# A change to a kernel

A Trainium2 kernel in Tile for eight cores. Each change is traced through the code before it is run; then its result is given, and at the end why.

## The inputs

From the reference program:

~~~python
D_MODEL = 1024
BATCH = 1
SEQ = 256
DEPTH = 2
HEAD_DIM = 64
ROT_DIM = HEAD_DIM // 4
ROPE_THETA = 500000.0
DIL_GROUPS = ((128, 1), (512, 4), (2048, 16))
HEADS_PER_DIL_GROUP = 2
N_HEADS_A = len(DIL_GROUPS) * HEADS_PER_DIL_GROUP
N_HEADS_B = 6
N_HEADS_M = 4
MOBA_BLOCK = 256
MOBA_TOPK = 3
MOBA_Q_CHUNK = 32
N_MEM = 256
D_FF = 4 * D_MODEL
N_BRANCH = 3
WIDTH_A = N_HEADS_A * HEAD_DIM
WIDTH_A_OUT = HEADS_PER_DIL_GROUP * HEAD_DIM
WIDTH_B = N_HEADS_B * HEAD_DIM
WIDTH_M = N_HEADS_M * HEAD_DIM
D_IN = 3 * WIDTH_A + 3 * WIDTH_B + WIDTH_M + N_BRANCH * D_MODEL
RMS_EPS = 1e-6
NEG_INF = -1e30
kernel_name = 'hybrid_dilated_moba_memory_block'
_drawn_inputs = setup_float32
def setup_float32(seed: int = 0) -> dict:
    key = jax.random.key(0)
    ks = jax.random.split(key, 16)
    def nrm(k, shape, fan_in):
        return jax.random.normal(k, shape, jnp.float32) * (fan_in ** -0.5)
    def gain(k, shape):
        return 1.0 + 0.05 * jax.random.normal(k, shape, jnp.float32)
    return {
        'x': jax.random.normal(ks[0], (BATCH, SEQ, D_MODEL), jnp.float32),
        'mem': jax.random.normal(ks[1], (BATCH, N_MEM, D_MODEL), jnp.float32),
        'norm_mix': gain(ks[2], (DEPTH, D_MODEL)),
        'w_in': nrm(ks[3], (DEPTH, D_MODEL, D_IN), D_MODEL),
        'w_proj_a': nrm(ks[4], (DEPTH, WIDTH_A_OUT, D_MODEL), WIDTH_A_OUT),
        'w_proj_b': nrm(ks[5], (DEPTH, WIDTH_B, D_MODEL), WIDTH_B),
        'w_proj_m': nrm(ks[6], (DEPTH, WIDTH_M, D_MODEL), WIDTH_M),
        'w_out': nrm(ks[7], (DEPTH, D_MODEL, D_MODEL), D_MODEL),
        'norm_mem': gain(ks[8], (DEPTH, D_MODEL)),
        'w_mem_kv': nrm(ks[9], (DEPTH, D_MODEL, 2 * WIDTH_M), D_MODEL),
        'norm_mlp': gain(ks[10], (DEPTH, D_MODEL)),
        'w_up': nrm(ks[11], (DEPTH, D_MODEL, D_FF), D_MODEL),
        'w_down': nrm(ks[12], (DEPTH, D_FF, D_MODEL), D_FF),
        'norm_final': gain(ks[13], (D_MODEL,)),
    }
def setup_float32(seed=0):
    import zlib
    import numpy as np
    out = dict(_drawn_inputs(seed))
    spreads = {}
    factors = {'norm_mix': 2.978, 'norm_mem': 8.0}
    for name, (base, spread) in spreads.items():
        noise = np.random.default_rng([zlib.crc32(name.encode()), seed]).standard_normal(out[name].shape)
        drawn = base * np.exp(spread * noise) if base else spread * noise
        out[name] = jnp.asarray(drawn.astype(out[name].dtype))
    for name, factor in factors.items():
        out[name] = (out[name] * factor).astype(out[name].dtype)
    return out
def setup_inputs():
    return {k: jnp.asarray(v).astype(jnp.bfloat16) for k, v in setup_float32(0).items()}
~~~

## The kernel

This version passes the check below. Lines that stand in the diff are not repeated here, as marked.

~~~python
import numpy as np
import ml_dtypes
from concourse import mybir
import concourse.bass as bass
from contextlib import ExitStack
F32 = mybir.dt.float32
BF = mybir.dt.bfloat16
ALU = mybir.AluOpType
ACTF = mybir.ActivationFunctionType
AX = mybir.AxisListType
G8 = [list(range(8))]
CORES = ("core_a", "core_b", "hbm")
def input_shard_spec():
    return {
        "w_up": (None, None, CORES),
        "w_down": (None, CORES, None),
    }
def _tables():
    alltok = np.arange(256)
    inv = 1.0 / (500000.0 ** (np.arange(0, 16, 2, dtype=np.float64) / 16))
    ang = alltok[None, :].astype(np.float64) * inv[:, None]
    cos, sin = np.cos(ang), np.sin(ang)
    C = np.ones((64, 256))
    S = np.zeros((64, 256))
    C[0:8], C[8:16] = cos, cos
    S[0:8], S[8:16] = -sin, sin
    one, zero = np.ones((64, 256)), np.zeros((64, 256))
    rope = np.zeros((8, 128, 2, 256))
    mask = np.zeros((8, 128, 2, 2, 256))
    flag = np.zeros((8, 128, 4))
    q, k = alltok[:, None], alltok[None, :]
    causal = k <= q
    gm = [causal & (q - k <= 128), causal & ((q - k) % 4 == 0), causal & ((q - k) % 16 == 0)]
    for c in range(8):
        f0 = 1.0 if c < 4 else 0.0
        c1, s1 = (C, S) if c < 4 else (one, zero)
        rope[c, :, 0], rope[c, :, 1] = np.concatenate([C, c1]), np.concatenate([S, s1])
        m0 = gm[c // 2] if c < 6 else causal
        m1 = causal if c < 4 else np.ones_like(causal)
        for u, m in enumerate((m0, m1)):
            mask[c, :, u, :, :] = np.where(m, 0.0, -1e30).reshape(128, 2, 256)
        flag[c, :, 0], flag[c, :, 1] = f0, 1.0 - f0
        flag[c, :64, 2], flag[c, 64:, 2] = 1.0, f0
        flag[c, 64:, 3] = 1.0 - f0
    bf = ml_dtypes.bfloat16
    sel = (np.arange(128)[:, None] % 32 == np.arange(128)[None, :] % 32)
    gsel = np.zeros((16, 4, 128))
# ... lines 48 to 53 stand in the diff
def kernel(tc, ins, outs):
    nc = tc.nc
    gsel_np, rope_np, mask_np, flag_np, id_np, sel_np = _tables()
    dram = dict(gsel=nc.inline_tensor(gsel_np, "t_gsel"), rope=nc.inline_tensor(rope_np, "t_rope"),
# ... lines 58 to 64 stand in the diff
        _emit(tc, ins, outs, dram, cp, wk, ps)
def _emit(tc, ins, outs, dram, cp, wk, ps):
    nc = tc.nc
    PE, DV, AC, PL, SP = nc.tensor, nc.vector, nc.scalar, nc.gpsimd, nc.sync
    x, mem, w_in = ins["x"], ins["mem"], ins["w_in"]
    def psum(shape, dt=F32):
        return ps.tile(shape, dt, tag="ps", name="psb")
    def mm(out, lhsT, rhs, start, stop, **kw):
        PE.matmul(out, lhsT=lhsT, rhs=rhs, start=start, stop=stop, skip_group_check=True, **kw)
    chain = []
    def load(out, in_, depth=3):
        d = SP.dma_start(out=out, in_=in_)
        if len(chain) >= depth:
            tc.add_manual_dep(d.ins, chain[-depth].ins.name, mybir.DependencyInfo(mybir.DependencyClass.Sync, mybir.DependencyReason.DATA),
                              reason="load window")
        chain.append(d)
    dummy = cp.tile([128, 1], F32, name="dummy")
    DV.memset(dummy[:], 0.0)
    AC.activation(dummy[:], dummy[:], ACTF.Exp)
    zw = cp.tile([128, 512], BF, name="zw")
    PL.memset(zw[:], 0.0)
    XA = cp.tile([128, 2, 1024], BF, name="XA", tag="tA")
    MA = cp.tile([128, 2, 1024], BF, name="MA", tag="tB")
    Xb0 = cp.tile([128, 256], BF, name="Xb0")
    ident = cp.tile([128, 128], BF, name="ident")
    sel = cp.tile([128, 128], F32, name="sel")
    flag = cp.tile([128, 4], F32, name="flag")
    GR = cp.tile([24, 128], BF, name="GR")
    GR2 = cp.tile([16, 256], BF, name="GR2")
    gsel = cp.tile([16, 4, 128], BF, name="gsel")
    mask = cp.tile([128, 2, 2, 256], BF, name="mask")
    rope = cp.tile([128, 2, 256], BF, name="rope")
    xv = x[0].rearrange("(i b) c -> i b c", b=2)
    mv = mem[0].rearrange("(i b) c -> i b c", b=2)
    AC.dma_start(out=ident[:], in_=dram["ident"][:, :])
    AC.dma_start(out=GR[0:8, :], in_=ins["norm_mix"][0].rearrange("(k c) -> k c", c=128))
    AC.dma_start(out=GR[8:24, :], in_=ins["norm_mem"][:, :].rearrange("l (k c) -> (l k) c", c=128))
    for q in range(2):
        load(XA[:, :, 512 * q:512 * q + 512], xv[:, :, 512 * q:512 * q + 512])
    load(MA[:, :, 0:512], mv[:, :, 0:512])
    pid = nc.partition_id()
    hi6 = (pid + 2) // 8
    hi4 = pid // 4
    c4 = pid % 4
    q0o = pid * 64 + hi6 * 1024
    q1o = pid * 64 + hi4 * 896 + 1152
    AC.dma_start(out=flag[:], in_=dram["flag"][bass.ds(pid * 128, 128), :])
    AC.dma_start(out=rope[:], in_=dram["rope"][bass.ds(pid * 128, 128), :])
    WU, WG, WM, WP, WO, WUP, WDN = [], [], [], [], [], [], []
    for l in range(2):
        wi = w_in[l].rearrange("(k p) c -> p k c", p=128)
        wu = cp.tile([128, 8, 384], BF, name=f"wu{l}")
        wm = cp.tile([128, 8, 3, 128], BF, name=f"wm{l}")
        DV.memset(wm[:, :, :, 0:64], 0.0)
        wmr = wk.tile([128, 8, 2, 64], BF, name="wmr", bufs=2)
        wmk = ins["w_mem_kv"][l].rearrange("(k p) c -> p k c", p=128)
        wuo = (q0o, q1o, q0o + 384, c4 * 64 + 1536, q0o + 768, c4 * 64 + 1920)
        def load_wu(i0, i1):
            for i in range(i0, i1):
                load(wu[:, :, 64 * i:64 * i + 64], wi[:, :, bass.ds(wuo[i], 64)])
        def load_wm(i):
            load(wmr[:, :, i, :], wmk[:, :, bass.ds(c4 * 64 + 256 * i, 64)])
        if l == 0:
            load_wu(0, 2)
            load(MA[:, :, 512:1024], mv[:, :, 512:1024])
            load_wm(0)
            load_wu(2, 4)
            load_wm(1)
            load_wu(4, 6)
            load(mask[:], dram["mask"][bass.ds(pid * 128, 128), :])
        else:
            load_wm(0)
            load_wm(1)
            load_wu(0, 6)
        if l == 0:
            SP.dma_start(out=GR2[0:4, :], in_=ins["norm_mix"][1].rearrange("(k c) -> k c", c=256))
            SP.dma_start(out=GR2[4:12, :], in_=ins["norm_mlp"][:, :].rearrange("l (k c) -> (l k) c", c=256))
            SP.dma_start(out=GR2[12:16, :], in_=ins["norm_final"].rearrange("(k c) -> k c", c=256))
            SP.dma_start(out=gsel[:], in_=dram["gsel"][:, :])
        wg = cp.tile([128, 8, 384], BF, name=f"wg{l}")
        for t in range(2):
            load(wg[:, 4 * t:4 * t + 4, :], wi[:, 4 * t:4 * t + 4, bass.ds(pid * 384 + 2560, 384)])
        wp = cp.tile([128, 6, 1024], BF, name=f"wp{l}", tag="wp")
        load(wp[:, 0, :], ins["w_proj_a"][l])
        for k in range(3):
            load(wp[:, 1 + k, :], ins["w_proj_b"][l][128 * k:128 * k + 128, :])
        for k in range(2):
            load(wp[:, 4 + k, :], ins["w_proj_m"][l][128 * k:128 * k + 128, :])
        if l == 0:
            xs = x[0][bass.ds(pid * 32, 32), :].rearrange("(p b) (j f) -> j b p f", b=2, j=4)
            for q in range(8):
                SP.dma_start(out=Xb0[16 * q:16 * q + 16, :], in_=xs[q // 2, q % 2])
            SP.dma_start(out=sel[:], in_=dram["sel"][:, :])
        wo = cp.tile([128, 4, 2, 1024], BF, name=f"wo{l}", tag="wo")
        wod = ins["w_out"][l].rearrange("(h r j f) c -> r f j h c", h=2, r=4, j=4, f=32)
        for h in range(2):
            for r in range(4):
                load(wo[32 * r:32 * r + 32, :, h, :], wod[r, :, :, h, :])
        wup = cp.tile([128, 8, 512], BF, name=f"wup{l}")
        for k in range(4):
            load(wup[:, 2 * k:2 * k + 2, :],
                 ins["w_up"][l][256 * k:256 * k + 256, :].rearrange("(k p) c -> p k c", p=128))
        wdn = cp.tile([128, 4, 1024], BF, name=f"wdn{l}")
        for k in range(4):
            load(wdn[:, k, :], ins["w_down"][l][128 * k:128 * k + 128, :])
        WU.append(wu); WG.append(wg); WM.append((wm, wmr)); WP.append(wp); WO.append(wo)
        WUP.append(wup); WDN.append(wdn)
    wps = psum([128, 512])
    def warm(n):
        for _ in range(n):
# ... lines 175 to 191 stand in the diff
        junk = wk.tile([128, 256], BF, name="junk")
# ... lines 193 to 202 stand in the diff
        return rs
    def gather(hb, nm, fill):
        HT = cp.tile([128, 2, 8, 128], BF, name=nm, tag={"HT": "tB", "HU0": "tC", "HU1": "tE"}[nm])
        hs = wk.tile([128, 2, 16, 2, 4], BF, name="hs")
        with tc.collective(replica_groups=G8, shared_outs=[HT[:]], sems=2) as cc:
            incs = []
            for h in range(2):
                pt = psum([128, 128], BF)
                PE.transpose(pt[:], hb[:, 128 * h:128 * h + 128], ident[:])
                ov = hs[:, h, :, :, :].rearrange("c p b j -> c j b p")
                p4 = pt[:].rearrange("c (j b p) -> c j b p", j=4, b=2)
                if h == 0:
                    DV.tensor_copy(ov, p4)
                else:
                    AC.activation(ov, p4, ACTF.Copy)
                incs.append(cc.remote_dma_broadcast_einops(
                    HT[:, h, :, :], hs[:, h, :, :, :].rearrange("c p b j -> c (p b j)"),
                    remote_sem=cc.sems[h], repeat="R p f -> S p R f"))
            fill()
            for h in range(2):
                cc.wait_inc(cc.sems[h], incs[h], acquire=[HT[:, h, :, :]])
        def rhs(kt):
            return HT[:, kt % 2, :, :].rearrange("c r (t j) -> c j (r t)", j=4)[:, kt // 2, :]
        def lhs(kt, b):
            return HT[:, kt % 2, :, :].rearrange("c r (p b j) -> c b j (r p)", b=2, j=4)[:, b, kt // 2, :]
        return rhs, lhs
    KTS = [0, 2, 4, 6, 1, 3, 5, 7]
    XH = cp.tile([128, 8, 2, 128], BF, name="XH")
    XL = cp.tile([128, 8, 2, 128], BF, name="XL", tag="tC")
    MT = cp.tile([128, 8, 2, 128], BF, name="MT")
    ssx = cp.tile([128, 4], F32, name="ssx")
    def sumsq(A, o, b, dve=False):
        if dve:
            junk = wk.tile([128, 1024], BF, name="junkd")
            DV.scalar_tensor_tensor(junk[:], A[:, b, :], 1.0, A[:, b, :], ALU.mult, ALU.mult,
                                    accum_out=ssx[:, o + b:o + b + 1])
            return
        junk = wk.tile([128, 1024], BF, name="junkx", bufs=2)
        AC.activation(junk[:], A[:, b, :], ACTF.Square, accum_out=ssx[:, o + b:o + b + 1])
    def tr_in(A, k0, n):
        pt = psum([128, n, 2, 128], BF)
        for k in range(n):
            for b in range(2):
                kt = k0 + k
                PE.transpose(pt[:, k, b, :], A[:, b, 128 * kt:128 * kt + 128], ident[:])
        return pt
    TB = [cp.tile([128, 2, 2, 256], F32, name="TB0"), cp.tile([128, 2, 2, 256], F32, name="TB1")]
    RV = cp.tile([128, 2, 2, 2], F32, name="RV")
    hrs = cp.tile([128, 2], F32, name="hrs")
    gB = cp.tile([128, 4, 256], BF, name="gB")
    rs4 = cp.tile([128, 4], F32, name="rs4")
    rhl = wk.tile([128, 2, 4], BF, name="rhl")
    dgs = wk.tile([128, 2, 4, 128], BF, name="dgs")
    def rstds(o):
        c = slice(o, o + 2)
        PL.tensor_scalar(ssx[:, c], ssx[:, c], 1.0 / 1024, 1e-6, ALU.mult, ALU.add)
        PL.tensor_tensor(rs4[:, c], ssx[:, c], nh[:, c], ALU.pow)
    def diags(o, en):
        c = slice(o, o + 2)
        en.tensor_copy(rhl[:, 0, c], rs4[:, c])
        en.tensor_tensor(rhl[:, 1, c], rs4[:, c], rhl[:, 0, c], ALU.subtract)
        for n in range(2):
            en.tensor_tensor(dgs[:, n, c, :], ident[:].unsqueeze(1).to_broadcast([128, 2, 128]),
                             rhl[:, n, c].unsqueeze(2).to_broadcast([128, 2, 128]), ALU.mult)
    def row_scales():
        rb = psum([128, 2, 256])
        nat = lambda ap: ap.rearrange("m (i b) -> m b i", b=2)
        for n in range(2):
            mm(nat(rb[:, 1, :]), L[:, 2, :], dgs[:, n, 2:4, :], n == 0, False)
        for n in range(2):
            mm(nat(rb[:, 0, :]), L[:, 0, :], dgs[:, n, 0:2, :], False, n == 1)
            mm(nat(rb[:, 1, :]), L[:, 1, :], dgs[:, n, 0:2, :], False, n == 1)
        for i in range(2):
            DV.tensor_tensor(TB[0][:, i, 1, :], rope[:, i, :], rb[:, 1, :], ALU.mult)
# ... lines 277 to 285 stand in the diff
        PL.tensor_scalar(fm[:], rs4[:, 2:4], flag[:, 1:2], None, ALU.mult)
        fx = wk.tile([128, 2], F32, name="fx")
        PL.tensor_scalar(fx[:], rs4[:, 0:2], flag[:, 0:1], None, ALU.mult)
        PL.tensor_copy(RV[:, 0, :, 0], rs4[:, 0:2])
        PL.tensor_tensor(RV[:, 0, :, 1], fx[:], fm[:], ALU.add)
        PL.memset(RV[:, 1, :, 0], 1.0)
        PL.tensor_scalar(RV[:, 1, :, 1], fm[:], flag[:, 0:1], None, ALU.add)
    def tables1(rms):
        for i in range(2):
            DV.tensor_tensor(TB[1][:, i, 1, :], rope[:, i, :], rms[:], ALU.mult)
            DV.tensor_scalar(TB[1][:, i, 0, :], rope[:, i, :], 0.125, None, ALU.mult)
    def gains():
        for w in range(4):
            gp = psum([128, 256])
            mm(gp[:], gsel[:, w, :], GR2[:], True, True)
            AC.activation(gB[:, w, :], gp[:], ACTF.Copy)
    m_rhs = lambda kt: MT[:, kt, :, :].rearrange("c b i -> c i b")
# ... lines 303 to 309 stand in the diff
        if i == 1:
            DV.tensor_tensor(wm[:, :, 2, 64:128], wmr[:, :, 1, :], gmb, ALU.mult)
            return
        kf = wk.tile([128, 8, 64], F32, name="kf")
        PL.tensor_tensor(kf[:], wmr[:, :, 0, :], gmb, ALU.mult)
        DV.tensor_tensor(wm[:, :, 0, 64:128], wmr[:, :, 0, :], gmb, ALU.mult)
        DV.tensor_tensor(wm[:, :, 1, 64:128], kf[:], wm[:, :, 0, 64:128], ALU.subtract)
    def flag_weight(l, i):
        w = WU[l][:, :, 192 + 128 * i:256 + 128 * i]
        DV.tensor_scalar(w, w, flag[:, 0:1], None, ALU.mult)
    def mem_k(l, T, start, k0=0, k1=8):
        wm = WM[l][0]
        for kt in range(k0, k1):
            for i in range(2):
                mm(T[1][:], wm[:, kt, i, :], m_rhs(kt), start and kt == 0 and i == 0, False)
    def mem_v(l, V, start):
        wm = WM[l][0]
        for b in range(2):
            for kt in range(8):
                mm(V[:, b, :], m_lhs(kt, b), wm[:, kt, 2, :], start and b == 0 and kt == 0, False)
    X = Xh = Xl = None
    rsn = None
    TV = None
    for l in range(2):
        wu, wg, wp, wo, wup, wdn = WU[l], WG[l], WP[l], WO[l], WUP[l], WDN[l]
        tb = TB[l]
        if l == 0:
            T = [psum([128, 256]) for _ in range(2)]
            V = psum([128, 2, 128])
            lhs = lambda kt, b: XH[:, kt, b, :]
            def t_l0(i, k0=0, k1=8):
                for kt in range(k0, k1):
# ... lines 342 to 358 stand in the diff
                t_l0(0, 0, 4)
                pm = tr_in(MA, 0, 4)
                t_l0(0, 4, 8)
                flag_weight(0, 0)
                DV.tensor_copy(MT[:, 0:4, :, :], pm[:])
                pm = tr_in(MA, 4, 4)
# ... lines 365 to 394 stand in the diff
            for h in range(2):
                for i in range(2):
                    for kt in KTS[4 * h:4 * h + 4]:
                        mm(T[i][:], wu[:, kt, 128 * i:128 * i + 128], rhs(kt), i == 0 and kt == 0, kt == 7)
        sh = wk.tile([128, 2, 256], F32, name="sh")
        t1 = wk.tile([128, 2, 256], F32, name="t1")
        t2 = wk.tile([128, 2, 256], F32, name="t2")
        kr = wk.tile([128, 256], F32, name="kr")
        tsb = wk.tile([128, 256], F32, name="tsb")
        AC.activation(tsb[:], T[1][:], ACTF.Copy)
        PL.tensor_tensor(t1[:, 1, :], tsb[:], tb[:, 0, 1, :], ALU.mult)
        if l == 1:
            DV.stream_shuffle(sh[:, 0, :], T[0][:], shuf)
            DV.tensor_tensor(t1[:, 0, :], T[0][:], tb[:, 0, 0, :], ALU.mult)
            DV.tensor_tensor(t2[:, 0, :], sh[:, 0, :], tb[:, 1, 0, :], ALU.mult)
            DV.tensor_tensor(QZ[0:64, 0, :], t1[0:64, 0, :], t2[0:64, 0, :], ALU.add)
        DV.stream_shuffle(sh[:, 1, :], tsb[:], shuf)
        DV.tensor_tensor(t2[:, 1, :], sh[:, 1, :], tb[:, 1, 1, :], ALU.mult)
        DV.tensor_tensor(kr[:], t1[:, 1, :], t2[:, 1, :], ALU.add)
        if l == 1:
            PL.tensor_tensor(QZ[64:128, 1, :], t1[64:128, 0, :], t2[64:128, 0, :], ALU.add)
        Vs = wk.tile([128, 2, 128], BF, name="Vs")
        def vpart():
            if l == 1:
                for b in range(2):
                    for kt in KTS:
                        mm(V[:, b, :], lhs(kt, b), wu[:, kt, 256:384], False, kt == 7)
            for b in range(2):
# ... lines 423 to 428 stand in the diff
        def gates(b, k0, k1):
            for i in range(k0, k1):
                kt = KTS[i]
                mm(zz[b][:].rearrange("p t j f -> p (t j f)"), lhs(kt, b), wg[:, kt, :], i == 0, i == 7)
        def tanh(b):
            AC.activation(GS[:, :, b, :, :].rearrange("p j t f -> p t j f"), zz[b][:], ACTF.Tanh,
                          scale=(hrs[:, b:b + 1] if l == 0 else 0.5))
        Ss = [None, None]
        def masks(u):
            Ss[u] = [psum([128, 256]) for b in range(2)]
            for b in range(2):
                mm(Ss[u][b][:], ident[:], mask[:, u, b, :], True, False)
        def scores(u):
            for b in range(2):
                mm(Ss[u][b][:], QZ[:, u, :].rearrange("p (i b) -> p b i", b=2)[:, b, :], kr[:], False, True)
        ST = wk.tile([128, 2, 2, 2], F32, name="ST")
        P = wk.tile([128, 2, 2, 256], BF, name="P")
        PT = wk.tile([128, 2, 2, 2, 128], BF, name="PT")
        OS = [wk.tile([128, 2, 64], BF, name=f"OS{u}") for u in range(2)]
        def softmax(u, b):
            DV.tensor_reduce(ST[:, u, b, 0:1], Ss[u][b][:], axis=AX.X, op=ALU.max, negate=True)
            AC.activation(P[:, u, b, :], Ss[u][b][:], ACTF.Exp, bias=ST[:, u, b, 0:1], accum_out=ST[:, u, b, 1:2])
        def transp(u, b):
            pt = psum([128, 2, 128], BF)
            for kt in range(2):
                PE.transpose(pt[:, kt, :], P[:, u, b, :].rearrange("p (i b) -> p b i", b=2)[:, kt, :], ident[:])
            DV.tensor_copy(PT[:, u, b, :, :], pt[:])
        def pv(u):
            o = psum([128, 2, 64])
            for b in range(2):
                for kt in range(2):
                    mm(o[:, b, :], PT[:, u, b, kt, :], Vs[:, kt, 64 * u:64 * u + 64], b == 0 and kt == 0, kt == 1)
            rd = wk.tile([128, 2], F32, name="rd", bufs=2)
            DV.reciprocal(rd[:], ST[:, u, :, 1])
# ... lines 463 to 520 stand in the diff
        for hh in range(2):
            for g in range(3):
                mm(ot0[64 * hh:64 * hh + 64, 0, :], OD[0][:, 2 * g + hh, :], DG[:, 2 * g + hh, :], g == 0, g == 2,
                   tile_position=(0, 64 * hh))
        mm(ot0[:, 1, :], OD[0][:, 6:8, :].rearrange("p r f -> p (r f)"), i32, True, True)
        DV.tensor_copy(OT[:, 0:4:3, :], ot0[:])
        ot1 = psum([128, 4, 32])
        for i in range(4):
# ... lines 529 to 541 stand in the diff
                for j in range(4):
# ... lines 543 to 558 stand in the diff
            PE.transpose(yT[:, h, :], yf[:, 128 * h:128 * h + 128], ident[:])
        AC.activation(yTs[:, 0, :], yT[:, 0, :], ACTF.Copy, scale=0.5)
        DV.tensor_scalar(yTs[:, 1, :], yT[:, 1, :], 0.5, None, ALU.mult)
        for i in range(8):
            h, jk = i // 4, i % 4
            for j in range(4):
                mm(Z[32 * j:32 * j + 32, :], yTs[:, h, 32 * jk:32 * jk + 32],
# ... lines 566 to 572 stand in the diff
            warm(2)
            AC.activation(X1[:], Z[:], ACTF.Copy)
            ms = tot_of(Z[:])
            rs = rstd(ms)
# ... lines 577 to 596 stand in the diff
            incs = []
            for n in range(2):
                ds = [psum([128, 2, 256]) for _ in range(2)]
# ... lines 600 to 606 stand in the diff
                incs.append(cc.remote_dma_broadcast_einops(
                    RD[64 * n:64 * n + 64, :, :], D[:, n, :, :, :].rearrange("p j b c -> p (j b) c"),
                    remote_sem=cc.sems[n], rearrange="R (S p) q f -> S (q p) R f"))
            if l == 0:
                T = [psum([128, 256]) for _ in range(2)]
                V = psum([128, 2, 128])
# ... lines 613 to 621 stand in the diff
        for r in range(8):
            mm(sm[:], ident[:], RD[:, r, :], r == 0, r == 7)
        X = wk.tile([128, 256], F32, name="X")
        DV.scalar_tensor_tensor(X[:], sm[:], rs2[:], X1[:], ALU.mult, ALU.add)
        ms = tot_of(X[:])
        rsn = rstd(ms)
        if l == 0:
            Xh = wk.tile([128, 256], BF, name="Xh")
            Xl = wk.tile([128, 256], BF, name="Xl")
            AC.activation(Xh[:], X[:], ACTF.Copy)
            PL.tensor_tensor(Xl[:], X[:], Xh[:], ALU.subtract)
            mem_k(1, T, True)
        else:
            warm(6)
    fo = wk.tile([128, 256], BF, name="fo")
    DV.scalar_tensor_tensor(fo[:], X[:], rsn[:], gB[:, 3, :], ALU.mult, ALU.mult)
    FO = cp.tile([32, 8, 4, 256], BF, name="FO", tag="wo")
    with tc.collective(replica_groups=G8, shared_outs=[FO[:]], sems=1) as cc:
        inc = 0
        for j in range(4):
            inc += cc.remote_dma_broadcast_einops(FO[:, :, j, :], fo[32 * j:32 * j + 32, :], remote_sem=cc.sems[0],
                                                  repeat="R p f -> S p R f")
        cc.wait_inc(cc.sems[0], inc, acquire=[FO[:]])
    ov = outs[0][0].rearrange("(r p b) c -> b p r c", p=16, b=2)
    for b in range(2):
        (SP, AC)[b].dma_start(out=ov[b], in_=FO[16 * b:16 * b + 16, :, :, :].rearrange("p r j c -> p r (j c)"))
~~~

## The check

Each version is built for the chip and then run in the instruction-level simulator with its race detector on. The run must end, and the outputs must be finite and agree with the reference within bounds. A version can fail by a data race, a semaphore race, a deadlock, NaN or inf, wrong values, a read of memory that it has not written, or a refusal by the build. The simulator fills memory that was never written with NaN and refuses most reads of bytes that still belong to an earlier tile. Tile gives a tile its slot at its first write; tiles of one tag take their slots in the order in which the code first writes them, while other ready work may be reordered; a deadlock over slots is found when the kernel is built. The race detector takes semaphore waits and drains, with what follows from them, as order. Queue order serves between TensorE's matmuls and transposes, except in the row-tile case below; on another engine it does not order a compute instruction's write after an earlier compute instruction's read, whatever the distance. It also counts as data races, when nothing orders them, two engines on one PSUM bank and 32-partition quadrant, reads included; two matmuls from different row tiles of one tiling mode into one bank and quadrant; and two Pool instructions in which different Q7 cores both read or both write the same 16 partitions, the cores being counted from each operand's start partition. A wait on an engine's compute instruction covers its earlier compute instructions. Most reads of SBUF or PSUM bytes last written under another tensor's name are refused, padding included.

## Change 1, to the kernel above

~~~diff
--- before.py
+++ after.py
@@ -48,6 +48,7 @@
     for w in range(4):
         for j in range(4):
             gsel[4 * w + j, w, 32 * j:32 * j + 32] = 1.0
+    sel = sel / 1024.0
     return (gsel.reshape(16, 512).astype(bf), rope.reshape(1024, 512).astype(bf),
             mask.reshape(1024, 1024).astype(bf), flag.reshape(1024, 4).astype(np.float32),
             np.eye(128).astype(bf), sel.astype(np.float32))
@@ -58,7 +59,8 @@
                 mask=nc.inline_tensor(mask_np, "t_mask"), flag=nc.inline_tensor(flag_np, "t_flag"),
                 ident=nc.inline_tensor(id_np, "t_id"), sel=nc.inline_tensor(sel_np, "t_sel"))
     with ExitStack() as st:
-        st.enter_context(tc.manual_schedule(engines={mybir.EngineType.PE, mybir.EngineType.SP}))
+        st.enter_context(tc.manual_schedule(engines={mybir.EngineType.PE, mybir.EngineType.SP, mybir.EngineType.DVE,
+                                                   mybir.EngineType.Activation}))
         cp = st.enter_context(tc.sbuf_pool(name="cp", bufs=1))
         wk = st.enter_context(tc.sbuf_pool(name="wk", bufs=1))
         ps = st.enter_context(tc.psum_pool(name="ps", bufs=8))
@@ -175,17 +177,20 @@
             mm(wps[:], zw[:, 0:128], zw[:], True, True)
     nh = cp.tile([128, 4], F32, name="nh")
     PL.memset(nh[:], -0.5)
+    eps = cp.tile([1, 128], F32, name="eps")
+    one = cp.tile([1, 1], F32, name="one")
+    PL.memset(eps[:], 1e-6)
+    PL.memset(one[:], 1.0)
     L = cp.tile([128, 3, 128], BF, name="L")
     PL.memset(L[:, 0, :], 0.125)
     PL.memset(L[:, 1:3, :], 1.0)
     PL.tensor_scalar(L[:, 1, 64:128], L[:, 1, 64:128], flag[:, 0:1], None, ALU.mult)
     PL.memset(L[:, 2, 0:64], 0.0)
     PL.tensor_scalar(L[:, 2, 64:128], L[:, 2, 64:128], flag[:, 1:2], None, ALU.mult)
-    warm(6)
+    warm(7)
     gps = psum([128, 24], BF)
     PE.transpose(gps[:], GR[:], ident[0:24, 0:24])
     gT = cp.tile([128, 24], F32, name="gT")
-    DV.tensor_copy(gT[:], gps[:])
     QZ = cp.tile([128, 2, 256], F32, name="QZ")
     PL.memset(QZ[:], 0.0)
     def tot_of(src):
@@ -193,10 +198,9 @@
         ss = wk.tile([128, 1], F32, name="ss")
         AC.activation(junk[:], src, ACTF.Square, accum_out=ss[:])
         tot = psum([128, 1])
-        mm(tot[:], sel[:], ss[:], True, True)
-        ms = wk.tile([128, 1], F32, name="ms")
-        DV.tensor_scalar(ms[:], tot[:], 1.0 / 1024, 1e-6, ALU.mult, ALU.add)
-        return ms
+        mm(tot[:], eps[:], one[:], True, False)
+        mm(tot[:], sel[:], ss[:], False, True)
+        return tot
     def rstd(ms):
         rs = wk.tile([128, 1], F32, name="rs")
         PL.tensor_tensor(rs[:], ms[:], nh[:, 0:1], ALU.pow)
@@ -277,9 +281,8 @@
         for u in range(2):
             h = slice(64 * u, 64 * u + 64)
             DV.tensor_tensor(QZ[h, u, :], q0[h, :], rb[h, 0, :], ALU.mult)
-        rms = cp.tile([128, 256], F32, name="rms")
         AC.activation(rms[:], rb[:, 1, :], ACTF.Identity, bias=flag[:, 2:3], scale=flag[:, 3:4])
-        return rms
+    rms = cp.tile([128, 256], F32, name="rms")
     def col_scales():
         PL.tensor_scalar(hrs[:], rs4[:, 0:2], 0.5, None, ALU.mult)
         fm = wk.tile([128, 2], F32, name="fm")
@@ -303,7 +306,8 @@
     m_lhs = lambda kt, b: MT[:, kt, b, :]
     shuf = list(range(8, 16)) + list(range(0, 8)) + list(range(16, 32))
     gm = cp.tile([128, 2, 8], BF, name="gm")
-    DV.tensor_scalar(gm[:], gT[:, 8:24].rearrange("p (l k) -> p l k", l=2), flag[:, 1:2], None, ALU.mult)
+    def mem_gain():
+        DV.tensor_scalar(gm[:], gT[:, 8:24].rearrange("p (l k) -> p l k", l=2), flag[:, 1:2], None, ALU.mult)
     def mem_weights(l, i):
         wm, wmr = WM[l]
         gmb = gm[:, l, :].unsqueeze(2).to_broadcast([128, 8, 64])
@@ -342,17 +346,21 @@
                     for n, A in enumerate((XH, XL)):
                         mm(T[i][:], wu[:, kt, 128 * i:128 * i + 128], A[:, kt, :, :].rearrange("c b i -> c i b"),
                            kt == 0 and n == 0, i == 0 and kt == 7 and n == 1)
-            with tc.manual_schedule(engines={mybir.EngineType.Activation, mybir.EngineType.DVE}):
+            if True:
                 sumsq(XA, 0, 0, True)
+                DV.tensor_copy(gT[:], gps[:])
                 sumsq(XA, 0, 1)
                 rstds(0)
                 diags(0, PL)
                 pts = [tr_in(XA, 2 * i, 2) for i in range(4)]
+                warm(2)
                 for kt in range(8):
                     AC.activation(XH[:, kt, :, :], pts[kt // 2][:, kt % 2, :, :], ACTF.Copy, scale=gT[:, kt:kt + 1])
                 for kt in range(8):
                     DV.scalar_tensor_tensor(XL[:, kt, :, :], pts[kt // 2][:, kt % 2, :, :], gT[:, kt:kt + 1],
                                             XH[:, kt, :, :], ALU.mult, ALU.subtract)
+                    if kt == 3:
+                        mem_gain()
                 sumsq(MA, 2, 0)
                 sumsq(MA, 2, 1)
                 rstds(2)
@@ -365,30 +373,32 @@
                 DV.tensor_copy(MT[:, 4:8, :, :], pm[:])
                 t_l0(1)
                 mem_weights(0, 0)
+                diags(2, DV)
                 sh0 = wk.tile([128, 256], F32, name="sh0")
                 q0 = wk.tile([128, 256], F32, name="q0")
                 t10 = wk.tile([128, 256], F32, name="t10")
                 DV.stream_shuffle(sh0[:], T[0][:], shuf)
                 DV.tensor_tensor(t10[:], T[0][:], rope[:, 0, :], ALU.mult)
                 PL.tensor_tensor(sh0[:], sh0[:], rope[:, 1, :], ALU.mult)
-                diags(2, DV)
                 DV.tensor_tensor(q0[:], t10[:], sh0[:], ALU.add)
                 mem_k(0, T, False, 0, 6)
-                rms = row_scales()
-                mem_k(0, T, False, 6, 8)
                 flag_weight(0, 1)
                 mem_weights(0, 1)
-                gains()
+                row_scales()
+                mem_k(0, T, False, 6, 8)
                 for b in range(2):
                     for kt in range(8):
                         mm(V[:, b, :], lhs(kt, b), wu[:, kt, 256:384], b == 0 and kt == 0, False)
                 mem_v(0, V, False)
+                gains()
                 col_scales()
         else:
             T, V = TV
             hb = wk.tile([128, 256], BF, name="hb")
             DV.scalar_tensor_tensor(hb[:], X[:], rsn[:], gB[:, 0, :], ALU.mult, ALU.mult)
             def fill1():
+                for i in range(2):
+                    flag_weight(1, i)
                 mem_v(1, V, True)
                 warm(3)
             rhs, lhs = gather(hb, "HT", fill1)
@@ -423,6 +433,7 @@
                 for u in range(2):
                     AC.activation(Vs[:, b, 64 * u:64 * u + 64], V[:, b, 64 * u:64 * u + 64], ACTF.Copy,
                                   scale=RV[:, l, b, u:u + 1])
+        vpart()
         GS = wk.tile([128, 4, 2, 3, 32], BF, name="GS")
         GA = cp.tile([128, 24, 32], BF, name=f"GA{l}")
         zz = [psum([128, 3, 4, 32]) for b in range(2)]
@@ -463,58 +474,73 @@
             DV.tensor_tensor(OS[u][:], o[:], rd[:].unsqueeze(2).to_broadcast([128, 2, 64]), ALU.mult)
         SD = cp.tile([32, 8, 2], F32, name=f"SD{l}")
         OD = [cp.tile([32, 8, 64], BF, name=f"OD{u}_{l}") for u in range(2)]
+        def group_weights():
+            nmv = SD[:, 0:6, 0].rearrange("p (g h) -> p g h", g=3)
+            dnv = SD[:, 0:6, 1].rearrange("p (g h) -> p g h", g=3)
+            mn = wk.tile([32, 2], F32, name="mn")
+            DV.tensor_reduce(mn[:], nmv.rearrange("p g h -> p h g"), axis=AX.X, op=ALU.min)
+            ee = wk.tile([32, 3, 2], F32, name="ee")
+            for h in range(2):
+                AC.activation(ee[:, :, h], nmv[:, :, h], ACTF.Exp, scale=-1.0, bias=mn[:, h:h + 1])
+            ww = wk.tile([32, 3, 2], F32, name="ww")
+            DV.tensor_tensor(ww[:], ee[:], dnv, ALU.mult)
+            sw = wk.tile([32, 2], F32, name="sw")
+            DV.tensor_reduce(sw[:], ww[:].rearrange("p g h -> p h g"), axis=AX.X, op=ALU.add)
+            wn = wk.tile([32, 3, 2], F32, name="wn")
+            DV.tensor_tensor(wn[:], ww[:], sw[:].unsqueeze(1).to_broadcast([32, 3, 2]), ALU.divide)
+            DV.tensor_tensor(DG[:], ident[0:32, 0:32].unsqueeze(1).to_broadcast([32, 6, 32]),
+                             wn[:].rearrange("p g h -> p (g h)").unsqueeze(2).to_broadcast([32, 6, 32]), ALU.mult)
+        DG = wk.tile([32, 6, 32], BF, name="DG")
         pat = "R (S p) b f -> S (b p) R f"
         with tc.collective(replica_groups=G8, shared_outs=[GA[:], SD[:], OD[0][:], OD[1][:]], sems=4) as cc:
-            gates(0, 0, 8)
+            if l == 1:
+                gates(0, 0, 8)
             masks(0)
             masks(1)
             scores(0)
-            for b in range(2):
-                softmax(0, b)
             scores(1)
-            vpart()
+            if l == 0:
+                gates(0, 0, 2)
+            for u in range(2):
+                for b in range(2):
+                    softmax(u, b)
             i_st = cc.remote_dma_broadcast_einops(SD[:], ST[:, 0, :, :], remote_sem=cc.sems[0], rearrange=pat)
+            cc.wait_inc(cc.sems[0], i_st, acquire=[SD[:]])
             transp(0, 0)
-            gates(1, 0, 2)
             transp(0, 1)
-            for b in range(2):
-                softmax(1, b)
+            if l == 0:
+                gates(0, 2, 4)
+            else:
+                gates(1, 0, 2)
             pv(0)
-            gates(1, 2, 6)
             i_o0 = cc.remote_dma_broadcast_einops(OD[0][:], OS[0][:], remote_sem=cc.sems[1], rearrange=pat)
-            cc.wait_inc(cc.sems[0], i_st, acquire=[SD[:]])
-            for b in range(2):
-                transp(1, b)
+            if l == 0:
+                gates(0, 4, 8)
+            else:
+                tanh(0)
+            transp(1, 0)
+            transp(1, 1)
+            gates(1, 2 * l, 2 * l + 2)
             pv(1)
-            gates(1, 6, 8)
             i_o1 = cc.remote_dma_broadcast_einops(OD[1][:], OS[1][:], remote_sem=cc.sems[3], rearrange=pat)
-            for b in range(2):
-                tanh(b)
+            gates(1, 2 * l + 2, 8)
+            if l == 0:
+                tanh(0)
+            group_weights()
+            tanh(1)
             i_ga = cc.remote_dma_broadcast_einops(GA[:].rearrange("p (r t) f -> p r (t f)", t=3),
                                                   GS[:].rearrange("p j b t f -> p (j b) (t f)"),
                                                   remote_sem=cc.sems[2], rearrange="R (S p) q f -> S (q p) R f")
             cc.wait_inc(cc.sems[1], i_o0, acquire=[OD[0][:]])
             cc.wait_inc(cc.sems[3], i_o1, acquire=[OD[1][:]])
+            warm(5)
             cc.wait_inc(cc.sems[2], i_ga, acquire=[GA[:]])
-        nmv = SD[:, 0:6, 0].rearrange("p (g h) -> p g h", g=3)
-        dnv = SD[:, 0:6, 1].rearrange("p (g h) -> p g h", g=3)
-        mn = wk.tile([32, 2], F32, name="mn")
-        DV.tensor_reduce(mn[:], nmv.rearrange("p g h -> p h g"), axis=AX.X, op=ALU.min)
-        dd = wk.tile([32, 3, 2], F32, name="dd")
-        DV.tensor_tensor(dd[:], nmv, mn[:].unsqueeze(1).to_broadcast([32, 3, 2]), ALU.subtract)
-        ee = wk.tile([32, 3, 2], F32, name="ee")
-        AC.activation(ee[:], dd[:], ACTF.Exp, scale=-1.0)
-        ww = wk.tile([32, 3, 2], F32, name="ww")
-        DV.tensor_tensor(ww[:], ee[:], dnv, ALU.mult)
-        sw = wk.tile([32, 2], F32, name="sw")
-        DV.tensor_reduce(sw[:], ww[:].rearrange("p g h -> p h g"), axis=AX.X, op=ALU.add)
-        rw = wk.tile([32, 2], F32, name="rw")
-        DV.reciprocal(rw[:], sw[:])
-        wn = wk.tile([32, 3, 2], F32, name="wn")
-        DV.tensor_tensor(wn[:], ww[:], rw[:].unsqueeze(1).to_broadcast([32, 3, 2]), ALU.mult)
-        DG = wk.tile([32, 6, 32], BF, name="DG")
-        DV.tensor_tensor(DG[:], ident[0:32, 0:32].unsqueeze(1).to_broadcast([32, 6, 32]),
-                         wn[:].rearrange("p g h -> p (g h)").unsqueeze(2).to_broadcast([32, 6, 32]), ALU.mult)
+        Z = psum([128, 256])
+        if l == 0:
+            mm(Z[:], ident[:], Xb0[:], True, False)
+        else:
+            mm(Z[:], ident[:], Xh[:], True, False)
+            mm(Z[:], ident[:], Xl[:], False, False)
         i32 = ident[0:32, 0:32]
         OT = wk.tile([128, 6, 32], BF, name="OT")
         ot0 = psum([128, 2, 32])
@@ -529,13 +555,7 @@
             mm(ot1[:, i, :], OD[1][:, 2 * i:2 * i + 2, :].rearrange("p r f -> p (r f)"), i32, True, True)
         AC.activation(OT[:, 1:3, :], ot1[:, 0:2, :], ACTF.Copy)
         DV.tensor_copy(OT[:, 4:6, :], ot1[:, 2:4, :])
-        Z = psum([128, 256])
-        if l == 0:
-            mm(Z[:], ident[:], Xb0[:], True, False)
-        else:
-            mm(Z[:], ident[:], Xh[:], True, False)
-            mm(Z[:], ident[:], Xl[:], False, False)
-        yf = None
+        Ys = []
         for n, (t, kts) in enumerate(((0, (0,)), (1, (3, 1, 2)), (2, (4, 5)))):
             Y = psum([128, 256])
             for i, kt in enumerate(kts):
@@ -543,16 +563,29 @@
                     mm(Y[32 * j:32 * j + 32, :], OT[:, kt, :],
                        wp[:, kt, :].rearrange("p (r j f) -> p r j f", r=8, j=4)[:, :, j, :],
                        i == 0, i == len(kts) - 1, tile_position=(0, 32 * j))
-            yt = wk.tile([128, 256], F32, name="yt", bufs=2)
-            DV.scalar_tensor_tensor(yt[:].rearrange("p (r f) -> p r f", r=8), GA[:, 8 * t:8 * t + 8, :], 1.0,
-                                    Y[:].rearrange("p (r f) -> p r f", r=8), ALU.add, ALU.mult)
-            if n == 0:
-                yf = yt
-            else:
-                ys = wk.tile([128, 256], F32 if n == 1 else BF, name=f"ys{n}")
-                DV.tensor_tensor(ys[:], yf[:], yt[:], ALU.add)
-                yf = ys
+            Ys.append((t, Y))
         warm(3)
+        yt = [wk.tile([128, 256], F32, name=f"yt{n}") for n in range(3)]
+        ys = [wk.tile([128, 256], F32 if n == 0 else BF, name=f"ys{n}") for n in range(2)]
+        def gated(n, h):
+            t, Y = Ys[n]
+            c = slice(128 * h, 128 * h + 128)
+            DV.scalar_tensor_tensor(yt[n][:, c].rearrange("p (r f) -> p r f", r=4),
+                                    GA[:, 8 * t + 4 * h:8 * t + 4 * h + 4, :], 1.0,
+                                    Y[:, c].rearrange("p (r f) -> p r f", r=4), ALU.add, ALU.mult)
+        def ysum(n, h):
+            c = slice(128 * h, 128 * h + 128)
+            DV.tensor_tensor(ys[n][:, c], (yt[0] if n == 0 else ys[0])[:, c], yt[n + 1][:, c], ALU.add)
+        for n in range(2):
+            for h in range(2):
+                gated(n, h)
+        gated(2, 0)
+        ysum(0, 0)
+        gated(2, 1)
+        ysum(1, 0)
+        ysum(0, 1)
+        ysum(1, 1)
+        yf = ys[1]
         yT = psum([128, 2, 128], BF)
         yTs = wk.tile([128, 2, 128], BF, name="yTs")
         for h in range(2):
@@ -566,7 +599,9 @@
                    wo[:, jk, h, 256 * j:256 * j + 256], False, i == 7, tile_position=(0, 32 * j))
         warm(1)
         hb = wk.tile([128, 256], BF, name="hb")
-        DV.tensor_tensor(hb[:], Z[:], gB[:, 1 + l, :], ALU.mult)
+        for h in range(2):
+            c = slice(128 * h, 128 * h + 128)
+            DV.tensor_tensor(hb[:, c], Z[:, c], gB[:, 1 + l, c], ALU.mult)
         X1 = wk.tile([128, 256], F32, name="X1")
         rs2 = wk.tile([128, 1], F32, name="rs2")
         def fill2():
@@ -577,20 +612,16 @@
             PL.tensor_tensor(rs2[:], rs[:], rs[:], ALU.mult)
             if l == 0:
                 tables1(rms)
-            warm(4)
+            warm(6)
         rhs, _ = gather(hb, f"HU{l}", fill2)
-        us = [psum([128, 2, 256]) for _ in range(2)]
-        aT = wk.tile([128, 4, 256], BF, name="aT")
+        us = [psum([128, 256]) for _ in range(4)]
+        aT = [wk.tile([128, 256], BF, name=f"aT{f}") for f in range(4)]
         for h in range(2):
             for f in range(4):
                 for kt in KTS[4 * h:4 * h + 4]:
-                    mm(us[f // 2][:, f % 2, :], wup[:, kt, 128 * f:128 * f + 128], rhs(kt),
-                       h == 0 and f % 2 == 0 and kt == KTS[0], kt == 7)
+                    mm(us[f][:], wup[:, kt, 128 * f:128 * f + 128], rhs(kt), kt == KTS[0], kt == 7)
         for f in range(4):
-            u = us[f // 2][:, f % 2, :]
-            r = wk.tile([128, 256], F32, name="relu", bufs=2)
-            AC.activation(r[:], u, ACTF.Relu)
-            DV.tensor_tensor(aT[:, f, :], r[:], r[:], ALU.mult)
+            DV.scalar_tensor_tensor(aT[f][:], us[f][:], 0.0, us[f][:], ALU.max, ALU.mult)
         D = wk.tile([128, 2, 2, 2, 256], BF, name="D")
         RD = cp.tile([128, 8, 256], BF, name=f"RD{l}", tag=("tA", "tD")[l])
         with tc.collective(replica_groups=G8, shared_outs=[RD[:]], sems=2) as cc:
@@ -600,7 +631,7 @@
                 for f in range(4):
                     for b in range(2):
                         mm(ds[b][:].rearrange("p j c -> p (j c)"),
-                           aT[:, f, :].rearrange("p (i b) -> p b i", b=2)[:, b, :],
+                           aT[f][:].rearrange("p (i b) -> p b i", b=2)[:, b, :],
                            wdn[:, f, 512 * n:512 * n + 512], f == 0, f == 3)
                 DV.tensor_copy(D[:, n, :, 0, :], ds[0][:])
                 AC.activation(D[:, n, :, 1, :], ds[1][:], ACTF.Copy)
@@ -613,9 +644,7 @@
                 TV = (T, V)
                 mem_weights(1, 0)
                 mem_weights(1, 1)
-                for i in range(2):
-                    flag_weight(1, i)
-            warm(7)
+            warm(9)
             for n in range(2):
                 cc.wait_inc(cc.sems[n], incs[n], acquire=[RD[64 * n:64 * n + 64, :, :]])
         sm = psum([128, 256])
~~~

### Trace

1. The diff, in order.
- `_tables`: `sel` is divided by 1024.
- `kernel`: DVE and Activation join the manual schedule for the whole body.
- Setup: new `eps` [1,128] and `one` [1,1], both F32 in SBUF; `warm(7)`; the copy into `gT` moves.
- `tot_of`: two matmuls into `tot` (PSUM, tag "ps"); the SBUF tile `ms` and its DVE `tensor_scalar` go; `tot` is returned.
- `row_scales`: `rms` is allocated outside.
- `mem_gain` wraps the write of `gm`.
- Layer 0 start: `diags(2, DV)`, `gains`, `flag_weight` move; `flag_weight(1, i)` goes to `fill1`; `vpart()` moves up.
- Attention: gate, transpose, tanh and wait order; `group_weights`, with `SD` awaited earlier.
- `Z` seeded earlier; `Ys` kept as three banks; gating in column halves; `hb` in halves.
- MLP: `us` is four [128,256] banks, `aT` four tiles, relu-square in one DVE instruction.
- Tail: `warm(9)`.

2. Scaling of `sel`. Does the mean keep its value? Before: `tot * 1/1024 + 1e-6`. Now `mm(tot[:], eps[:], one[:], True, False)` writes 1e-6 × 1 to each of 128 rows, and `mm(tot[:], sel[:], ss[:], False, True)` adds sum/1024. 1/1024 is exact in F32. Output shape: [1,128].T @ [1,1] = [128,1], matching. The first start clears the bank's bits on all four quadrants, the second adds. Both start at partition 0 and run on TensorE in order. `eps` and `one` are written by Pool memsets before either is read. The number in `tot` is right.

3. Who reads `tot` now? `tot_of` ends `return tot`, so at the printed calls `ms = tot_of(Z[:])` / `rs = rstd(ms)` and `ms = tot_of(X[:])` / `rsn = rstd(ms)`, the name `ms` is a PSUM tile made by `psum([128, 1])`, that is `ps.tile(..., tag="ps")` from `tc.psum_pool`. The body of `rstd` is a context line of the diff: `PL.tensor_tensor(rs[:], ms[:], nh[:, 0:1], ALU.pow)`, and `PL` is `nc.gpsimd`. Does another line copy `tot` to SBUF in between? The removed `DV.tensor_scalar(ms[:], tot[:], ...)` was that copy, and no replacement is printed in `tot_of` or in `rstd`. So a GpSimd instruction takes a PSUM operand, in0, in both layers. The Trainium skill, under "PSUM — Partial Sum Buffer", states that GpSimd can neither read nor write PSUM and that any such operand fails the back end's verifier. The engine is named explicitly, so there is no free engine choice to move it elsewhere.

4. The relu change: `DV.scalar_tensor_tensor(aT[f][:], us[f][:], 0.0, us[f][:], ALU.max, ALU.mult)`. Are both tensor inputs legal? in0 and in1 are the same PSUM bank. The same page says a VectorE instruction may take at most one tensor input from PSUM, and that the second is read as zeros with no error reported. For f = 0, 1, 2, 3 that would give max(u,0) × 0 = 0, hence an MLP contribution of zero. The previous code read PSUM once, by ScalarE, then multiplied from SBUF. This is a second fault, in the values if the instruction is admitted, or in the build if it is not.

5. Slots with eight banks. Does `us` × 4 overrun? At the MLP: `wps` 1, `us` 4, then `ds` 2 = 7. The second pair of `ds` makes 9, so it must wait for a released `us`; the four DVE reads of `us` come before the first `ds` matmul that needs `aT[3]`, and depend on nothing after it. During attention at layer 0: `wps`, `V`, `Ss` 4, `zz[0]` = at most 7, so a bank is left for the first `transp`, and `softmax` frees `Ss[0]` with no later TensorE work. For `Ys`: `wps`, `Z`, three `Y` = 5, with `ot0` and `ot1` in the same stretch at most 7, then `yT`. No slot cycle shows.

6. Order on the now manual queues. `DV.tensor_copy(gT[:], gps[:])` precedes the `XH` copies that scale by `gT`, and `mem_gain()` sits at `kt == 3`, before `mem_weights(0, 0)`, which reads `gm`. `flag_weight(1, i)` in `fill1` is traced before the `T` matmuls that read `wu` after the gather. `rms` is a local of `_emit` assigned before `row_scales()` is called, and `tables1(rms)` reads it afterwards. Each writer comes first under the same name.

7. `SD` wait: could the earlier wait hang? `i_st` is sent after `softmax`, on every core, and the wait follows directly. The data of the send, `ST[:, 0]`, comes from local work, and the send needs no peer's `SD`, so each peer sends before any peer is required to have received it. `OD` and `GA` sends likewise carry local products; `group_weights` needs `SD`, and `tanh(1)`, which feeds the `GA` send, stands behind it on the Activation queue, but no `SD` send waits for `GA`. No cycle across cores.

8. `group_weights`: `Exp` with `scale=-1.0, bias=mn[:, h:h+1]` gives exp(mn − nm), the old exp(−(nm − mn)). `ALU.divide` by `sw` replaces reciprocal and multiply. `DG` is allocated before the collective and written before `ot0` reads it. Same algebra.

9. Gating halves: for h = 1, `GA[:, 8t+4 : 8t+8]` is 4 × 32 = 128 columns against `Y[:, 128:256]`, one PSUM input and one SBUF input. The order `ysum(0,0)`, `ysum(1,0)`, `ysum(0,1)`, `ysum(1,1)` follows the `yt` it uses. Columns agree.

10. Weighing. Step 3 is certain: it is fixed when the instruction is formed, on every core and schedule, before any data flows. Step 4 would matter only in a run. No race or hang was found that could come ahead of a build check. The expected outcome is that the build turns away the GpSimd read of PSUM in `rstd`; should that be let through, the doubled PSUM input of the relu step threatens the values.

Verdict before the run: the build refuses it (chance of passing: 5 in 100).

### Result

The version was refused by the build.

~~~text
ValueError: I-738 (InstTensorTensor): ins[0], tensor 'psb_734', is in PSUM, which the Pool engine (nc.gpsimd) cannot read or write, and the compiler refuses it. Issue this instruction on nc.vector or nc.scalar, or give it a tensor in SBUF
~~~

## Trying a fix

Step 3 found this fault. The message's Pool instruction with ins[0] 'psb_734' in PSUM is the pow in rstd, fed by return tot; the repair can supply an SBUF copy in tot_of, which serves every caller. Step 4's doubled PSUM input in the relu line is a second misuse of PSUM operands, mended too.

~~~diff
--- before.py
+++ after.py
@@ -201,5 +201,7 @@
         mm(tot[:], eps[:], one[:], True, False)
         mm(tot[:], sel[:], ss[:], False, True)
-        return tot
+        ms = wk.tile([128, 1], F32, name="ms")
+        DV.tensor_copy(ms[:], tot[:])
+        return ms
     def rstd(ms):
         rs = wk.tile([128, 1], F32, name="rs")
@@ -622,5 +624,7 @@
                     mm(us[f][:], wup[:, kt, 128 * f:128 * f + 128], rhs(kt), kt == KTS[0], kt == 7)
         for f in range(4):
-            DV.scalar_tensor_tensor(aT[f][:], us[f][:], 0.0, us[f][:], ALU.max, ALU.mult)
+            r = wk.tile([128, 256], F32, name="relu")
+            AC.activation(r[:], us[f][:], ACTF.Relu)
+            DV.tensor_tensor(aT[f][:], r[:], r[:], ALU.mult)
         D = wk.tile([128, 2, 2, 2, 256], BF, name="D")
         RD = cp.tile([128, 8, 256], BF, name=f"RD{l}", tag=("tA", "tD")[l])
~~~

Pool's pow now reads SBUF, and the matmuls still scale the sum and add 1e-6. The relu reads PSUM once and squares from SBUF. One relu buffer costs 1024 bytes per partition, half of what the original held, so space should suffice. The copy stands where the removed DVE instruction stood. The remaining risk is a race or a slot deadlock on the reordered manual queues, which the build's refusal would have hidden. Chance of passing: 77 in 100.

The patched version stopped with an error in the simulator.

~~~text
concourse.bass_interp.WorkerFailure: Worker process crashed during simulation: 2 (exit code 1), 3 (exit code 1), 4 (exit code 1), 6 (exit code 1), 7 (exit code 1), 8 (exit code 1)
Worker 2 raised NotImplementedError: DVE TensorTensor wait:S[DVE_88]>=50 out=[dt.float32@wn_595_set:[[6, 32], [1, 6]]] in=[dt.float32@ww_591_set:[[6, 32], [1, 6]], dt.float32@sw_593_set:[[2, 32], [0, 3], [1, 2]]] op=AluOpType.divide  update:S[DVE_88]++1 layer=timed_kernel: divide has no VectorE implementation on trn2 (neuron-cc rejects it); use GpSimd
(The other workers' errors are in this exception's `raised`, and on stderr.)
~~~

### A second try, on top of the first

The first fault is gone: the build accepted the version, and a fault that it hid now shows. Worker 2 stopped on a DVE TensorTensor whose op is divide, with output wn_595, a [6, 32], [1, 6] float32 pattern, and inputs ww_591 and sw_593, the latter repeated by step 0 over the 3 groups. The message says that divide has no VectorE implementation on trn2. The line is DV.tensor_tensor(wn[:], ww[:], sw[:]...to_broadcast([32, 3, 2]), ALU.divide) in group_weights, where the change folded a reciprocal and a multiplication into one divide. Step 8 judged only the algebra. The repair must give the same quotient with operations VectorE has. The removed reciprocal of the [32, 2] sums and its product do so, as pv does, and stay in DVE's order. No other printed line divides.

~~~diff
--- before.py
+++ after.py
@@ -490,5 +490,7 @@
             DV.tensor_reduce(sw[:], ww[:].rearrange("p g h -> p h g"), axis=AX.X, op=ALU.add)
             wn = wk.tile([32, 3, 2], F32, name="wn")
-            DV.tensor_tensor(wn[:], ww[:], sw[:].unsqueeze(1).to_broadcast([32, 3, 2]), ALU.divide)
+            rw = wk.tile([32, 2], F32, name="rw")
+            DV.reciprocal(rw[:], sw[:])
+            DV.tensor_tensor(wn[:], ww[:], rw[:].unsqueeze(1).to_broadcast([32, 3, 2]), ALU.mult)
             DV.tensor_tensor(DG[:], ident[0:32, 0:32].unsqueeze(1).to_broadcast([32, 6, 32]),
                              wn[:].rearrange("p g h -> p (g h)").unsqueeze(2).to_broadcast([32, 6, 32]), ALU.mult)
~~~

The kernel before the change used this reciprocal and multiplication on the same shapes and passed, so the unsupported operation is gone and the weights stay the same. The tile rw takes 8 bytes per partition before padding, and both instructions follow the sum that feeds them. The run stopped inside the first attention stage, so later parts, the matmul seeds of tot, the gating halves and the race checks over them, are still untested. Chance of passing: 80 in 100.

The patched version passed the check.

The run confirms that the three hunks together pass the check; the patched version was not run on a chip. The patch cures the refusal and the unsupported divide. The relu hunk was not tested alone, so its need rests on the PSUM rule of step 4. Given up are the direct read of `tot` by its consumer, the one-instruction relu-square and the single divide. The `sel` scaling and the `eps` matmul stay.

## Why change 1 failed

The rule that decides the case comes from the first message and from the Trainium skill ("PSUM — Partial Sum Buffer"): the Pool engine cannot access PSUM. Before the change, `DV.tensor_scalar(ms[:], tot[:], 1.0 / 1024, 1e-6, ALU.mult, ALU.add)` protected `rstd`, since it carried the sum into SBUF. Which call of `rstd` was refused is not shown.

The second fault has its own rule, from the second message: VectorE has no divide on trn2. The reciprocal and the product had kept the weights within what that engine offers.

On a chip. The build refuses this version, so no program exists and nothing reaches a chip.

The trace in hindsight. The forecast was right, and by the real cause. Step 3 decided it: it followed `tot` through `return tot` into the Pool `pow`, and noted that the only copy to SBUF was gone.

Step 4's fault, `us[f][:]` given twice as a PSUM input to one VectorE instruction, was not named by either message. The first try removed it together with the Pool read, so no run shows whether the build would refuse it or what the simulator would compute. Step 10's claim that it would matter only in a run was therefore not established, and step 4 itself had left a refusal by the build open. The second fault that did show was the `ALU.divide` of step 8, which compared the algebra and did not ask whether VectorE has the operation. As to step 5's slot count, the patched version met no deadlock.

To carry over. When a change removes a copy out of PSUM and returns the PSUM tile in its place, follow the returned name to each consumer and check that its engine can read PSUM, even where the consumer's line is unchanged. When it swaps one operation for another, check that the engine has the new one, and not only that the algebra agrees.
